# A change to a kernel

A Trainium2 kernel in raw Bass. Each change is traced through the code before it is run; then its result is given, and at the end why.

## The inputs

From the reference program:

~~~python
D_MODEL = 1024
BATCH = 1
SEQ = 512
DEPTH = 4
N_MIXERS = 3
N_A = (DEPTH + 2) // 3
N_B = (DEPTH + 1) // 3
N_C = DEPTH // 3
D_RNN = 1280
A_HEADS = 16
A_HEAD_DIM = D_RNN // A_HEADS
A_CONV = 4
LRU_C = 8.0
D_SGU = D_MODEL
SGU_CHUNK = 128
SGU_GROUPS = 8
SGU_GROUP_DIM = D_SGU // SGU_GROUPS
D_CONV = D_MODEL
C_CONV = 3
D_FF = 4 * D_MODEL
EPS = 1e-6
DEPTH_2 = 1
HEAD_DIM = 64
RWKV_HEADS = 16
RWKV_DIM = RWKV_HEADS * HEAD_DIM
DECAY_LORA = 64
AAA_LORA = 64
GATE_LORA = 160
GN_EPS = HEAD_DIM * 1e-5
RWKV_IN = 3 * RWKV_DIM + DECAY_LORA + AAA_LORA + GATE_LORA
DIL_GROUPS = ((128, 1), (512, 4), (2048, 16))
HEADS_PER_GROUP = 4
ATTN_HEADS = 3 * HEADS_PER_GROUP
ATTN_DIM = ATTN_HEADS * HEAD_DIM
ATTN_OUT_DIM = HEADS_PER_GROUP * HEAD_DIM
IN_SPLITS = (RWKV_DIM, RWKV_DIM, RWKV_DIM, DECAY_LORA, AAA_LORA, GATE_LORA,
             ATTN_DIM, ATTN_DIM, ATTN_DIM, D_MODEL, D_MODEL)
N_IN = RWKV_IN + 3 * ATTN_DIM + 2 * D_MODEL
MEM_LEN = 256
XATTN_HEADS = 4
def setup_inputs(seed=0):
    out = dict(first_inputs(seed))
    for name, value in second_inputs(seed + 1).items():
        if name != "x":
            out[name + "_2"] = value
    return out
def setup_inputs(seed=0):
    import zlib
    import numpy as np
    out = dict(_drawn_inputs(seed))
    spreads = {}
    factors = {'a_gate_a_b': 3.317,
     'norm_mix_g_2': 4.253,
     'a0_2': 4.094,
     'gn_w_2': 8.0,
     'gn_b_2': 8.0,
     'norm_x_g_2': 8.0,
     'norm_mem_g_2': 8.0,
     'norm_ffn_g_2': 11.236,
     'norm_final_g_2': 7.452}
    for name, (base, spread) in spreads.items():
        noise = np.random.default_rng([zlib.crc32(name.encode()), seed]).standard_normal(out[name].shape)
        drawn = base * np.exp(spread * noise) if base else spread * noise
        out[name] = __import__('jax').numpy.asarray(drawn.astype(out[name].dtype))
    for name, factor in factors.items():
        out[name] = (out[name] * factor).astype(out[name].dtype)
    return out
~~~

## The kernel

This version passes the check below. Parts that the changes do not touch are left out, as marked.

~~~python
import math
from contextlib import ExitStack
import concourse.bass as bass
from concourse import mybir
ALU = mybir.AluOpType
ACT = mybir.ActivationFunctionType
AX = mybir.AxisListType
F32 = mybir.dt.float32
F32R = mybir.dt.float32r
P = 128
T = 512
D = 1024
ND = D // P
# ... lines 14 to 20 left out
CH = 64
NC = T // CH
NH2 = 8
# ... lines 24 to 26 left out
class Stage:
    def __init__(self, name, w, groups, upg, kb, col, row0=0, rhs="x", kind="plain", period=None, swap=False,
                 n=T, only1=False, hook=False):
        self.name, self.w, self.groups, self.upg, self.kb, self.col, self.row0 = name, w, groups, upg, kb, col, row0
        self.rhs, self.kind, self.period, self.swap, self.n, self.only1, self.hook = rhs, kind, period, swap, n, only1, hook
class At:
    def __init__(self, st, i, c, half):
        self.j, self.st, self.c, self.i, self.half_i = i + c, st, c, i, half
    def unit(self, s):
        return self.i * self.st.upg + (self.st.u0 + self.c * self.st.upg + s)
    def slot(self, s):
        return (self.st.u0 + self.c * self.st.upg + s) % 2
    def turn(self, s):
        return self.half_i * self.st.upg + (self.st.u0 + self.c * self.st.upg + s) // 2
    def group(self):
        return self.i + (self.st.g0 + self.c)
    def pair(self):
        return (self.st.g0 + self.c) % 2
def run_groups(eng, st, body):
    c = 0
    if st.hook:
        body(At(st, 0, 0, 0), True)
        c = 1
    per = st.period or 2
    n = (st.groups - c) // per if st.loop else 0
    if n >= 2:
        with eng.Fori(0, n) as i:
            for s in range(per):
                body(At(st, i * per, c + s, i * (per // 2)), False)
        c += n * per
    while c < st.groups:
        body(At(st, 0, c, 0), False)
        c += 1
def build(nc, a, out):
    ctx = ExitStack()
    base = nc.sbuf_base
    PERS = (base + 63) // 32 * 32
    used = [PERS]
    def pers(name, shape, dt=F32):
        n = 4
        for s in shape[1:]:
            n *= s
        off = used[0]
        used[0] += (n + 31) // 32 * 32
        return nc.alloc_sbuf_tensor_at(name, shape, dt, offset=off)
# ... lines 72 to 77 stand in the diff
    XH_AT = used[0]
    xh = pers("xh", [P, ND, T], F32R)
    xl = pers("xl", [P, ND, T], F32R)
    ident = pers("ident", [P, P])
    ones = pers("ones", [P, P])
# ... lines 83 to 89 stand in the diff
    prm = [pers(f"prm{i}", [P, P]) for i in range(4)]
    small = pers("small", [P, 64])
    c8 = pers("c8", [P, 2, 2 * NR])
    ARENA = used[0]
    LIMIT = nc.sbuf_top
    def at(name, kib, shape, dt=F32, base_at=None):
        n = 4
        for s in shape[1:]:
            n *= s
        off = (ARENA if base_at is None else base_at) + int(kib * KIB)
        assert base_at is not None or off + n <= LIMIT, (name, off + n, LIMIT)
        return nc.alloc_sbuf_tensor_at(name, shape, dt, offset=off)
# ... lines 102 to 112 left out
    th = at("th", 0, [P, NR, T], base_at=XH_AT)
# ... lines 114 to 139 left out
    AR = at("AR", 0, [P, NC, NH2, 2, CH])
    BT = at("BT", 32, [P, NC, NH2, CH])
    KT = at("KT", 48, [P, NC, NH2, CH])
    VT = at("VT", 64, [P, NH2, T])
    gd = at("gd", 84, [P, 2, T])
    w2a2 = at("w2a2", 88, [P, D])
    wda = at("wda", 92, [P, T])
# ... lines 147 to 156 stand in the diff
    tgti = at("tgti", 30.75, [P, CH], mybir.dt.int32, base_at=XH_AT)
    inta = at("inta", 31, [P, CH], mybir.dt.int32, base_at=XH_AT)
    intb = at("intb", 31.25, [P, CH], mybir.dt.int32, base_at=XH_AT)
    srcf = at("srcf", 31.5, [P, CH], base_at=XH_AT)
    tgtf = at("tgtf", 31.75, [P, CH], base_at=XH_AT)
    gl = at("gl", 0, [P, 16, T], base_at=XH_AT)
# ... lines 163 to 178 left out
    ps = [ctx.enter_context(nc.psum_tensor(f"ps{i}", [P, T], F32)) for i in range(8)]
# ... lines 180 to 185 left out
    units = sem("units_multiplied")
# ... lines 187 to 194 left out
    S = {}
    def s(name):
        if name not in S:
            S[name] = sem(name)
        return S[name]
    stages = {}
    order = []
    count = dict(u=0, g=0, a=0, q=0, t=0, n=0)
    def stage(name, *args, **kw):
        st = Stage(name, *args, **kw)
        st.u0, st.g0, st.a0, st.q0, st.t0, st.n0 = (count[k] for k in "ugaqtn")
        st.norm = (count["q"], count["n"] - 1)
        back = {"x": ND, "h": 16, "y": 5 * st.upg if st.upg == 2 else ND + 2 * (name == "merge"), "m": None}[st.rhs]
        st.need0 = count["t"] - back if (st.hook or st.rhs in "hy") and back else None
        st.s0 = 8 * count["n"]
        st.nosplit = name in ("l3_mlp_down1", "ffn_down1")
        st.loop = st.kind in ("relu", "resid", "fin", "gelu", "sigm", "scale", "gelusq")
# ... lines 212 to 222 left out
        stages[name] = st
# ... lines 224 to 226 left out
        stages[name] = (count["t"], count["a"])
# ... lines 228 to 231 left out
        stages[name] = (count["q"], count["n"], count["a"], count["t"])
# ... lines 233 to 244 left out
    for l in range(4):
# ... lines 246 to 261 left out
        stages[f"l{l}_out"].gain = G_MLP + 8 * l
        mlp(f"l{l}_mlp", a["mlp_w1"][l], a["mlp_w2"][l], G_MIX + 8 * (l + 1) if l < 3 else None)
        if l == 3:
            stages["l3_mlp_down1"].gain = G_FIN
# ... lines 266 to 273 left out
    stage("rkv", w2nd, 12, 1, 8, lambda j: j % 3 * D + j // 3 * 256, kind="rkv")
    tiles_split("ysplit", ND + 2)
    stage("merge", None, 8, 1, None, lin(0), rhs="y", kind="merge")
# ... lines 277 to 287 left out
    def weights(st, j, su):
        if st.kind == "merge":
# ... lines 290 to 292 left out
    def sp_stage(sp, st):
        def body(p, first):
            for su in range(st.upg):
                w, r, kb, c = weights(st, p.j, su)
                src = w.rearrange("(k p) n -> p k n", p=P)[:, r:r + kb, bass.ds(c, 256)]
                sp.wait_ge(lower, p.unit(su) + 1)
                sp.dma_start(raw[:, p.slot(su), 0:kb], src).then_inc(landed[p.slot(su)], 16)
        run_groups(sp, st, body)
    def act_split(act, p, su):
        act.wait_ge(landed[p.slot(su)], p.turn(su) * 16 + 16)
        act.wait_ge(units, p.unit(su) + 1)
        nc.scalar.activation(wh[:, p.slot(su)], raw[:, p.slot(su)], ACT.Copy).then_inc(upper, 1)
    def dve_split(dve, p, su):
        dve.wait_ge(upper, p.unit(su) + 1)
        nc.vector.tensor_tensor(wl[:, p.slot(su)], raw[:, p.slot(su)], wh[:, p.slot(su)],
                                ALU.subtract).then_inc(lower, 1)
# ... lines 309 to 314 stand in the diff
        ops = srcs[st.rhs]
        need = (lambda k: st.need0 + k + 1) if st.need0 is not None else None
        def body(p, first):
            banks = [ps[2 * p.pair()], ps[2 * p.pair() + 1]]
            pe.wait_ge(evac, p.group() * 2 + 2)
            for su in range(st.upg):
                slot = p.slot(su)
                kb = st.kb if st.kind != "merge" else (8, 2)[p.c % 2]
# ... lines 323 to 325 left out
                if st.swap:
                    nt = 4 if st.rhs == "x" else 2
                    for tt in range(nt):
                        bank = banks[tt // (nt // 2)]
                        o = bank[:, tt % (nt // 2) * 256:tt % (nt // 2) * 256 + 256]
                        for k in range(kb):
                            if need and tt == 0 and p.c == 0:
                                pe.wait_ge(split, need(k))
                            for n_, (wt, oi) in enumerate(terms):
                                last = nc.tensor.matmul(o, ops[oi][:, k, tt * P:tt * P + P], wt[:, slot, k],
                                                        start=k == 0 and n_ == 0, stop=k == kb - 1 and n_ == 2)
                    last.then_inc(units, 1)
                    continue
                mts = (1,) if st.kind == "lora" and p.c == 1 else (0, 1)
                for k in range(kb):
                    kk = k0 + k
                    if st.kind == "merge" and p.c % 2:
                        kk = ND + k
                    if need and (p.c < 1 or st.kind == "merge"):
                        pe.wait_ge(split, need(kk))
                    for mt in mts:
                        for n_, (wt, oi) in enumerate(terms):
                            last = nc.tensor.matmul(banks[mt][:, 0:st.n], wt[:, slot, k, mt * P:mt * P + P],
                                                    ops[oi][:, kk, 0:st.n],
                                                    start=k == 0 and su == 0 and n_ == 0,
                                                    stop=k == kb - 1 and su == st.upg - 1 and n_ == 2)
                last.then_inc(units, 1)
            if first:
                pe_norm(pe, st.norm)
            if st.kind == "rkv" and p.c % 3 == 2:
# ... lines 356 to 361 left out
    def act_norm(act, n):
        act.wait_ge(ssum, n[1] + 1)
        nc.scalar.activation(sd[:, 0], ps[4][:], ACT.Sqrt, scale=1.0 / D, bias=small[:, 0:1]).then_inc(rooted, 1)
# ... lines 365 to 368 left out
    def link(ins):
        links[0] += 1
        ins.then_inc(chain, 1)
        nc.vector.wait_ge(chain, links[0])
# ... lines 373 to 376 left out
    def act_stage(act, st, dest=None, fn=None, custom=None):
        def body(p, first):
# ... lines 379 to 383 left out
            for mt in range(2):
# ... lines 385 to 398 left out
                elif st.kind == "gelusq":
                    nc.scalar.activation(dest[:, bass.ds(t, 1)], tmp[:, mt:mt + 1, 0:T], fn).then_inc(acted, 1)
                    act.wait_ge(acted, p.i * 2 + (st.a0 + 2 * p.c + mt + 3))
                    nc.scalar.activation(sq[:, mt:mt + 1], dest[:, bass.ds(t, 1)], ACT.Square).then_inc(squared, 1)
                elif st.kind in ("gelu", "sigm"):
                    nc.scalar.activation(dest[:, bass.ds(t, 1)], tmp[:, mt:mt + 1, 0:T], fn).then_inc(acted, 1)
        run_groups(act, st, body)
    def pool_stage(pool, st):
        if st.kind not in ("relu", "fin", "gelusq"):
            return
        if st.kind in ("fin", "gelusq"):
            pool_norm_start(pool, st.n0)
        def body(p, first):
            for mt in range(2):
# ... lines 413 to 415 left out
                else:
                    pool.wait_ge(squared, p.i * 2 + (st.s0 + 2 * p.c + mt + 1))
                    pool.wait_ge(pooled, p.i * 2 + (st.q0 + 2 * p.c + mt + 1))
                    nc.gpsimd.tensor_tensor(acc[:], acc[:], sq[:, mt], ALU.add).then_inc(pooled, 1)
# ... lines 420 to 424 left out
    def dve_stage(dve, st, dest=None, custom=None):
        def body(p, first):
# ... lines 427 to 429 left out
            dve.wait_ge(units, p.unit(st.upg - 1) + 3)
# ... lines 431 to 444 left out
            elif st.kind in ("resid", "fin"):
                for mt in range(2):
                    xt = x[:, bass.ds(t0 + mt, 1)]
                    nc.vector.tensor_tensor(xt, xt, ps[b + mt][:].rearrange("p (a n) -> p a n", a=1),
                                            ALU.add).then_inc(evac, 1)
# ... lines 450 to 493 left out
    def pool_init(pool):
        pool.sem_inc(lower, 2)
        pool.sem_inc(units, 2)
# ... lines 497 to 502 left out
        nc.gpsimd.memset(small[:, 0:1], EPS).then_inc(made, 1)
        nc.gpsimd.memset(small[:, 1:2], GN_EPS).then_inc(made, 1)
# ... lines 505 to 513 left out
    def pool_squares(pool, norm):
        q0, n = norm[0], norm[1]
        pool_norm_start(pool, n)
        for t in range(ND):
            pool.wait_ge(squared, 8 * n + t + 1)
            pool.wait_ge(pooled, q0 + t + 1)
            nc.gpsimd.tensor_tensor(acc[:], acc[:], sq[:, t % 2], ALU.add).then_inc(pooled, 1)
# ... lines 521 to 534 left out
    def act_resplit(act, norm, g, first):
        q0, n, a0, _ = norm
        for t in range(ND):
            act.wait_ge(s("x_set"), first + t + 1)
            nc.scalar.activation(xh[:, t], x[:, t], ACT.Copy, scale=col(0, g + t)).then_inc(acted, 1)
# ... lines 540 to 557 left out
    def act_init(act):
# ... lines 559 to 561 left out
        nc.scalar.activation(small[:, 24:44], small[:, 4:24], ACT.Exp, scale=-1.0).then_inc(s("lambda_exp"), 1)
    def dve_softplus(dve):
# ... lines 564 to 579 left out
        link(nc.vector.scalar_tensor_tensor(out=q, in0=q, scalar=2.0, in1=z, op0=ALU.mult, op1=ALU.add))
        link(nc.vector.tensor_scalar(z2, q, -8.0, None, ALU.mult))
        link(nc.vector.tensor_scalar(q, q, 8.0, None, ALU.mult))
        nc.vector.tensor_copy(small[:, 4:5], q[:, 0:1]).then_inc(s("c8_ready"), 1)
    alinks = [0]
    def alink(ins):
        alinks[0] += 1
        ins.then_inc(s("scalar_chain"), 1)
        nc.scalar.wait_ge(s("scalar_chain"), alinks[0])
    plinks = [0]
    def plink(ins):
        plinks[0] += 1
        ins.then_inc(s("pool_chain"), 1)
        nc.gpsimd.wait_ge(s("pool_chain"), plinks[0])
    def act_upper(act, name, t, f, src=None, to=None):
        act.wait_ge(s(name + "_y"), src if src is not None else t + 1)
        nc.scalar.activation((yh if to is None else to)[:, t], f, ACT.Copy).then_inc(acted, 1)
    def dve_lower_y(dve, name, t, f):
        dve.wait_ge(acted, stages[name][1] + t + 3)
# ... lines 599 to 626 left out
    def dve_conv4(l):
        n, j = f"l{l}", l // 3
        def custom(p, b):
# ... lines 630 to 632 left out
            for mt in range(2):
# ... lines 634 to 641 left out
                nc.vector.scalar_tensor_tensor(out=xc[:, t], in0=xpad[:, mt, 0:T], scalar=w(0), in1=xc[:, t],
                                               op0=ALU.mult, op1=ALU.add).then_inc(s(n + "_xc"), 1)
# ... lines 644 to 679 left out
    def dve_a(dve, l):
        n = f"l{l}"
        for t in range(NR):
            dve.wait_ge(s(n + "_exp"), t + 1)
            link(nc.vector.tensor_tensor(tmp[:, t % 2, 0:T], ra[:, t], ra[:, t], ALU.mult))
            nc.vector.scalar_tensor_tensor(out=th[:, t], in0=tmp[:, t % 2, 0:T], scalar=1.0, in1=th[:, t],
                                           op0=ALU.add, op1=ALU.mult).then_inc(s(n + "_var"), 1)
# ... lines 687 to 737 left out
    def dve_b(dve, norm):
# ... lines 739 to 743 left out
        dve.wait_ge(acted, stages["l1_u"].a0 + 10)
# ... lines 745 to 808 left out
    def dve_tok(p, b):
        for tt in range(4):
            ins = nc.vector.tensor_scalar(vt[:, tt, p.j * 256:p.j * 256 + 256], ps[b + tt // 2][:, tt % 2 * 256:tt % 2 * 256 + 256],
                                          rscol[:, tt:tt + 1], None, ALU.mult)
            if tt % 2:
                ins.then_inc(evac, 1)
    def pe_rscol(pe):
        pe.wait_ge(evac, stages["q"].g0 * 2 + 6)
# ... lines 817 to 831 left out
    def pe_attn(pe):
        pe.wait_ge(evac, (stages["v"].g0 + 3) * 2 + 4)
# ... lines 834 to 864 left out
    def dve_attn(dve):
        def score(n):
# ... lines 867 to 871 left out
            for g, k0, at_ in segs:
                w = (i + 1 - k0) * P
                x0 = k0 * P + P * (3 - i)
                ins = nc.vector.scalar_tensor_tensor(out=sc[:, n % 2, at_:at_ + w], in0=dist[:, g, x0:x0 + w],
                                                     scalar=-8.0 * slopes[4 * g + h], in1=ps[4 + g][:, 0:w],
                                                     op0=ALU.mult, op1=ALU.add)
            ins.then_inc(s("at_scored"), 1)
# ... lines 879 to 894 left out
    def act_attn(act):
# ... lines 896 to 901 left out
        for n, (h, i) in enumerate(combos):
# ... lines 903 to 908 left out
            for b in range(0, nb, 4):
                m = min(4, nb - b)
                ins = nc.scalar.activation(pt[:, b:b + m], ps[(7, 0, 1)[b // 4]][:, 0:m * P].rearrange("p (a n) -> p a n", n=P), ACT.Copy)
            ins.then_inc(s("at_pt"), 1)
    def act_gates(p):
        act = nc.scalar
        for mt in range(2):
# ... lines 916 to 920 left out
            act.wait_ge(acted, stages["gates"].a0 + t + 3)
            act.dma_start(gate_spill[t], gsp[:, mt]).then_inc(s(f"gate_stored{mt}"), 16)
    def shift(p, b, mt, mu, dest, done=None):
# ... lines 924 to 926 left out
        ins = nc.vector.scalar_tensor_tensor(out=dest, in0=hf[:, mt], scalar=col(3, mu), in1=tmp[:, mt, 1:T + 1],
                                             op0=ALU.mult, op1=ALU.add)
        if done:
            ins.then_inc(s(done), 1)
        else:
            link(ins)
    def dve_lora(p, b):
        if p.j == 0:
            nc.vector.wait_ge(acted, stages["gates"].a0 + 18)
# ... lines 936 to 942 left out
        else:
            nc.vector.memset(small[:, 44:45], 0.0).then_inc(evac, 1)
# ... lines 945 to 972 left out
    def act_pair(act, q):
# ... lines 974 to 987 left out
        act.dma_start(bonus_spill[q], T3).then_inc(s("bonus_stored"), 16)
    def c3(t_):
        return t_.rearrange("p (c n) -> p c n", c=NC)
    def dve_pair(dve, q):
        r, k = rt[:, q % 2], rt[:, 2 + q % 2]
        nc.vector.memset(small[:, 46:47], 0.0).then_inc(s("pair_start"), 1)
        dve.wait_ge(s("pair_gates"), 2 * q + 1)
        if q:
            dve.wait_ge(s("bonus_stored"), 16 * q)
        link(nc.vector.tensor_tensor_scan(T2, rmask[:], T1, 0.0, ALU.mult, ALU.add))
# ... lines 998 to 1002 left out
        link(nc.vector.scalar_tensor_tensor(out=T6, in0=k, scalar=col(2, KKC + q), in1=T1, op0=ALU.mult, op1=ALU.mult))
        link(nc.vector.tensor_tensor(T1, T6, T4, ALU.mult))
        dve.wait_ge(s("pair_exp"), 3 * q + 3)
        nc.vector.scalar_tensor_tensor(out=AR[:, :, q, 0, :], in0=c3(T6), scalar=-1.0, in1=c3(T3), op0=ALU.mult, op1=ALU.mult)
        link(nc.vector.tensor_tensor(BT[:, :, q, :], c3(T1), c3(T2), ALU.mult))
        link(nc.vector.tensor_scalar(T4, T4, -1.0, col(2, KAC + q), ALU.add, ALU.mult))
        link(nc.vector.scalar_tensor_tensor(out=T4, in0=T4, scalar=1.0, in1=k, op0=ALU.add, op1=ALU.mult))
        nc.vector.tensor_tensor(KT[:, :, q, :], c3(T4), c3(T2), ALU.mult)
        nc.vector.tensor_tensor(AR[:, :, q, 1, :], c3(r), c3(T5), ALU.mult)
        link(nc.vector.tensor_copy(PCt[:, :, q:q + 1], c3(T5)[:, :, CH - 1:CH]))
# ... lines 1013 to 1015 left out
        nc.vector.tensor_tensor(T3, ps[7][:], VT[:, q], ALU.mult).then_inc(s("pair_bonus"), 1)
    def dve_rkv(p, b):
# ... lines 1018 to 1021 left out
        for mt in range(2):
            q = 2 * jj + mt
            dest = (rt[:, mt], rt[:, 2 + mt], VT[:, q])[which]
# ... lines 1025 to 1028 left out
            nc.vector.wait_ge(s("k_shifted"), 2 * jj + 2)
        if which == 2:
            dve_pair(nc.vector, 2 * jj)
            dve_pair(nc.vector, 2 * jj + 1)
    def act_rkv(p):
# ... lines 1034 to 1040 stand in the diff
        link(nc.vector.tensor_copy(i64[0:64], ident[0:64, 0:64]))
        link(nc.vector.tensor_copy(i64[64:P], ident[64:P, 64:P]))
        dve.wait_ge(s("token_numbers"), 3)
        link(nc.vector.tensor_tensor(mk[:, 0], srcf[:], tgtf[:], ALU.is_lt))
        link(nc.vector.tensor_tensor(mk[:, 1], srcf[:], tgtf[:], ALU.is_le))
        for l in range(6):
            if l == 5:
                link(nc.vector.tensor_copy(mk[:, 7], mk[:, 0]))
            else:
                link(nc.vector.tensor_scalar(inta[:], srci[:], l + 1, None, ALU.logical_shift_right))
                link(nc.vector.tensor_scalar(intb[:], tgti[:], l + 1, None, ALU.logical_shift_right))
                link(nc.vector.tensor_tensor(mk[:, 2 + l], inta[:], intb[:], ALU.is_equal))
# ... lines 1053 to 1059 stand in the diff
        plink(nc.gpsimd.iota(srci[64:P], pattern=[[0, CH]], base=0, channel_multiplier=1))
        nc.gpsimd.iota(tgti[:], pattern=[[1, CH]], base=0, channel_multiplier=0).then_inc(s("token_numbers"), 1)
        pool.wait_ge(s("token_numbers"), 1)
# ... lines 1063 to 1172 stand in the diff
            cs = slice(q * P, q * P + P)
            if q:
                pe.wait_ge(s("hd_centred"), q)
            mm(ps[4][:], headones[:], VT[:, q], start=True, stop=True).then_inc(s("hd_mean"), 1)
            if q:
                pe.wait_ge(s("ysplit_y"), q)
            mm(ps[6][:], g2s[:, 0, cs], gd[:, 0], start=True, stop=False)
            mm(ps[6][:], g2s[96:P, 1, cs], gd[96:P, 1], start=False, stop=True).then_inc(s("hd_gate"), 1)
# ... lines 1181 to 1186 stand in the diff
            act.wait_ge(s("hd_var"), q + 1)
            act.activation(gns[:, 0], ps[5][:], ACT.Sqrt, scale=1.0 / 64, bias=small[:, 1:2]).then_inc(s("hd_root"), 1)
            act_upper(act, "ysplit", q, VT[:, q])
# ... lines 1190 to 1195 stand in the diff
                .then_inc(s("hd_centred"), 1)
            dve.wait_ge(s("hd_root"), q + 1)
            link(nc.vector.reciprocal(gns[:, 2], gns[:, 0]))
            link(nc.vector.scalar_tensor_tensor(out=VT[:, q], in0=VT[:, q], scalar=col(3, GNW + q), in1=gns[:, 2], op0=ALU.mult, op1=ALU.mult))
            dve.wait_ge(s(f"bonus_back{q % 2}"), 16 * (q // 2 + 1))
            link(nc.vector.scalar_tensor_tensor(out=VT[:, q], in0=VT[:, q], scalar=col(3, GNB + q), in1=bon[:, q % 2], op0=ALU.add, op1=ALU.add))
            dve.wait_ge(s("hd_gate"), q + 1)
            nc.vector.tensor_tensor(VT[:, q], VT[:, q], ps[6][:], ALU.mult).then_inc(s("ysplit_y"), 1)
            dve_lower_y(dve, "ysplit", q, VT[:, q])
        dve.wait_ge(split, stages["ysplit"][0] + ND)
# ... lines 1206 to 1212 stand in the diff
        pool.wait_ge(s("bonus_stored"), 16 * ND)
        for q in range(ND):
            if q >= 2:
                pool.wait_ge(s("ysplit_y"), q - 1)
            pool.dma_start(bon[:, q % 2], bonus_spill[q]).then_inc(s(f"bonus_back{q % 2}"), 16)
# ... lines 1218 to 1222 left out
    def dve_merge(p, b):
# ... lines 1224 to 1226 left out
        for mt in range(2):
# ... lines 1228 to 1230 left out
            else:
# ... lines 1232 to 1235 left out
                dve.tensor_tensor(mg[:, t], mg[:, t], gl[:, t], ALU.add).then_inc(s("msplit_y"), 1)
    def act_msplit(act):
        act.wait_ge(units, stages["merge"].u0 + 10)
# ... lines 1239 to 1256 left out
    def act_mem(act):
# ... lines 1258 to 1261 left out
        act.activation(msq[:, 2:4], msq[:, 0:2], ACT.Sqrt, scale=1.0 / D, bias=small[:, 0:1]).then_inc(s("mem_root"), 1)
        for t in range(ND):
            act.wait_ge(s("mem_turned"), t + 1)
            act.activation(mh[:, t], ps[4 + t % 2][:, 0:MEM], ACT.Copy, scale=col(0, G_MEM + t)).then_inc(s("mem_upper"), 1)
# ... lines 1266 to 1280 left out
    def pe_cross(pe):
        pe.wait_ge(evac, (stages["memv"].g0 + 4) * 2 + 4)
# ... lines 1283 to 1312 left out
    def act_cross(act):
        for n in range(17):
# ... lines 1315 to 1318 left out
            if n and n % 4 == 0:
# ... lines 1320 to 1323 left out
                for t in range(2):
                    act.activation(ptx[:, t], ps[6 + t][:], ACT.Copy).then_inc(s("cx_pt"), 1)
        for t in range(ND):
            act.wait_ge(s("cx_y"), t + 1)
            act.activation(yh[:, t], qx[:, t], ACT.Copy).then_inc(acted, 1)
    def dve_cross(dve):
# ... lines 1330 to 1333 left out
        def top(n):
# ... lines 1335 to 1337 left out
            link(nc.vector.tensor_reduce(stx[:, n % 4:n % 4 + 1], ps[4 + n % 2][:, 0:MEM], AX.X, ALU.max))
# ... lines 1339 to 1349 left out
        for t in range(ND):
            dve.wait_ge(acted, stages["xsplit"][1] + t + 3)
            nc.vector.tensor_tensor(yl[:, t], qx[:, t], yh[:, t], ALU.subtract).then_inc(split, 1)
    def sp_extra(sp, name):
# ... lines 1354 to 1358 left out
        if name == "wq":
            sp.wait_ge(units, stages["wq"].u0 + 2)
            sp_mem(sp)
    def pool_second(pool):
# ... lines 1363 to 1368 stand in the diff
        pool_mlp(pool, "ffn")
    def pe_second(pe):
        pe_norm(pe, MIDPREV)
        pe_stage(pe, G["q"])
# ... lines 1373 to 1378 left out
        pe_stage(pe, G["rkv"])
        pe_chunks(pe)
        pe_heads(pe)
        pe_stage(pe, G["merge"])
# ... lines 1383 to 1392 left out
    def act_second(act):
# ... lines 1394 to 1401 left out
        act_stage(act, G["rkv"], custom=act_rkv)
        act_chunks(act)
        act_heads(act)
        act_stage(act, G["merge"], custom=lambda p: None)
# ... lines 1406 to 1416 left out
    def dve_second(dve):
        dve_mid(dve)
        nc.vector.memset(small[:, 45:46], 0.0).then_inc(s("dist_free"), 1)
# ... lines 1420 to 1428 left out
        nc.vector.memset(small[:, 45:46], 0.0).then_inc(s("rkv_done"), 1)
# ... lines 1430 to 1443 left out
    def pe_final(pe):
        pe_norm(pe, final_norm)
        for c in range(4):
            for half in range(2):
                n_ = 2 * c + half
                if n_ >= 4:
                    pe.wait_ge(s("out_copied"), n_ - 3)
# ... lines 1451 to 1460 left out
    def act_final(act):
        act_norm(act, final_norm)
        for n_ in range(8):
            act.wait_ge(s("out_turned"), n_ + 1)
            nc.scalar.activation(xtok[:, n_ // 2, n_ % 2 * T:n_ % 2 * T + T], ps[4 + n_ % 4][:], ACT.Copy).then_inc(s("out_copied"), 1)
# ... lines 1466 to 1480 left out
        for st in order:
# ... lines 1482 to 1584 left out
~~~

## The check

Each version is built for the chip and then run in the instruction-level simulator with its race detector on. The run must end, and the outputs must be finite and agree with the reference within bounds. A version can fail by a data race, a semaphore race, a deadlock, NaN or inf, wrong values, a read of memory that it has not written, or a refusal by the build. The simulator fills memory that was never written with NaN and refuses most reads of bytes that still belong to an earlier tile.

## Change 1, to the kernel above

~~~diff
--- before.py
+++ after.py
@@ -72,6 +72,7 @@
     def sem(name):
         return ctx.enter_context(nc.semaphore(name))
     raw = pers("raw", [P, 2, 8, 256])
+    WH_AT = used[0]
     wh = pers("wh", [P, 2, 8, 256], F32R)
     wl = pers("wl", [P, 2, 8, 256], F32R)
     x = pers("x", [P, ND, T])
@@ -83,7 +84,9 @@
     headones = pers("headones", [P, P])
     rs = pers("rs", [P, T])
     acc = pers("acc", [P, T])
+    TMP_AT = used[0]
     tmp = pers("tmp", [P, 2, T + 8])
+    HF_AT = used[0]
     hf = pers("hf", [P, 2, T])
     sq = hf
     sd = hf
@@ -147,10 +150,18 @@
     PCt = at("PC", 94, [P, NC, NH2])
     XT_AT = XH_AT - 16 * KIB
     rt = at("rt", 0, [P, 8, T], base_at=XT_AT)
-    names = ["Vt", "Bt", "Kt", "TM", "X", "Z", "Yt", "W0", "U", "ST"]
-    ck = {n_: at("c" + n_, 2 * i_, [P, NH2, CH], base_at=XH_AT) for i_, n_ in enumerate(names)}
-    TLB = at("TLB", 20, [P, NH2, 2, CH], base_at=XH_AT)
-    TLK = at("TLK", 24, [P, NH2, 2, CH], base_at=XH_AT)
+    TLB = [at(f"TLB{i_}", 4 * i_, [P, NH2, 2, CH], base_at=XH_AT) for i_ in range(2)]
+    Z, X, W0, Yt, U, ST, TLK1a, TLK1b = (at(n_, 8 + 2 * i_, [P, NH2, CH], base_at=XH_AT) for i_, n_ in
+                                         enumerate(["Z", "X", "W0", "Yt", "U", "ST", "TLK1a", "TLK1b"]))
+    TLK1 = [TLK1a, TLK1b]
+    Zd = at("Zd", 24, [P, NH2, P], base_at=XH_AT)
+    VS, BS, KS, AS = (at(n_, 4 * i_, [P, NH2, P], base_at=XT_AT) for i_, n_ in enumerate(["VS", "BS", "KS", "AS"]))
+    TM0, TM1, Ytd, Ud, STd, Vtd0, Vtd1, Btd = (at(n_, 4 * i_, [P, NH2, P], base_at=WH_AT) for i_, n_ in
+                                               enumerate(["TM0", "TM1", "Ytd", "Ud", "STd", "Vtd0", "Vtd1", "Btd"]))
+    TM, Vtd = [TM0, TM1], [Vtd0, Vtd1]
+    Ktd = at("Ktd", 88, [P, NH2, P])
+    Vt = [at("Vt0", 92, [P, NH2, CH]), at("Vt1", 0, [P, NH2, CH], base_at=TMP_AT)]
+    TLK0 = at("TLK0", 0, [P, NH2, P], base_at=HF_AT)
     mk = at("mk", 28, [P, 8, CH], base_at=XH_AT)
     i64 = at("i64", 30.25, [P, CH], base_at=XH_AT)
     srci = at("srci", 30.5, [P, CH], mybir.dt.int32, base_at=XH_AT)
@@ -309,6 +320,8 @@
     def split_next(fn, eng, p, st):
         for su in range(st.upg):
             if st is order[-1] and p.c == st.groups - 1 and su == st.upg - 1:
+                return
+            if st.name == "rkv" and p.c == st.groups - 1:
                 return
             fn(eng, p, su + 1)
     def pe_stage(pe, st):
@@ -1034,7 +1047,6 @@
         if p.j % 3 == 2:
             act_pair(nc.scalar, p.j // 3 * 2)
             act_pair(nc.scalar, p.j // 3 * 2 + 1)
-    Vt, Bt, Kt, TM, X, Z, Yt, W0, U, ST = (ck[n_] for n_ in names)
     HP = (slice(0, 64), slice(64, P))
     cols = lambda q: slice(q * CH, q * CH + CH)
     def dve_chunk_masks(dve):
@@ -1053,7 +1065,6 @@
                 link(nc.vector.tensor_tensor(mk[:, 2 + l], mk[:, 2 + l], mk[:, 0], ALU.mult))
         for l in range(5, 0, -1):
             link(nc.vector.tensor_tensor(mk[:, 2 + l], mk[:, 2 + l], mk[:, 1 + l], ALU.subtract))
-        link(nc.vector.memset(ST[:], 0.0))
     def pool_tokens(pool):
         pool.wait_ge(s("rkv_done"), 1)
         plink(nc.gpsimd.iota(srci[0:64], pattern=[[0, CH]], base=0, channel_multiplier=1))
@@ -1063,110 +1074,224 @@
         nc.gpsimd.tensor_copy(srcf[:], srci[:]).then_inc(s("token_numbers"), 1)
         pool.wait_ge(s("token_numbers"), 2)
         nc.gpsimd.tensor_copy(tgtf[:], tgti[:]).then_inc(s("token_numbers"), 1)
-    def each_head(fn):
-        for hp in range(2):
-            for q in range(NH2):
-                last = fn(HP[hp], q)
+    mm = nc.tensor.matmul
+    YB, XB, ZB = 4, 5, 6
+    WB, UB, DSB, OB = 7, 4, 5, 3
+    PB, PK = (0, 1), (2, 3)
+    TURN = (0, 1, 7)
+    def diag(t_, hp):
+        return t_[HP[hp], :, hp * CH:hp * CH + CH]
+    def pairs_of(bank, left, right):
+        for q in range(NH2):
+            last = mm(ps[bank][:, cols(q)], left[:, q], right(q), start=True, stop=True)
         return last
-    mm = nc.tensor.matmul
+    def pe_turn(pe, c, i_):
+        src = (VS, BS, KS)[i_]
+        pe.wait_ge(s("ck_filled"), 4 * c + (3, 1, 2)[i_])
+        pairs_of(TURN[i_], src, lambda q: i64[:]).then_inc(s("ck_turned"), 1)
+    def pe_products(pe, c, src, banks, place, done):
+        pe.wait_ge(s("ck_filled"), 4 * c + place)
+        for q in range(NH2):
+            last = mm(ps[banks[q // 4]][:, q % 4 * P:q % 4 * P + P], src[:, q], AR[:, c, q].rearrange("p a n -> p (a n)"),
+                      start=True, stop=True)
+        last.then_inc(s(done), 1)
     def pe_chunks(pe):
         pe.wait_ge(s("chunk_masks"), 1)
+        pe_products(pe, 0, BS, PB, 1, "ck_bprod")
+        pe_products(pe, 0, KS, PK, 2, "ck_kprod")
+        pe.wait_ge(s("ck_bmasked"), 1)
+        for i_ in range(3):
+            pe_turn(pe, 0, i_)
         for c in range(NC):
-            n = 64 * c
+            b, more = c % 2, c < NC - 1
+            pe.wait_ge(s("ck_t0"), c + 1)
+            pairs_of(ZB, TM[0], lambda q: i64[:]).then_inc(s("ck_xprod"), 1)
+            for l in range(1, 6):
+                pe.wait_ge(s("ck_x"), 5 * c + l)
+                pairs_of(YB, TM[l % 2], lambda q: X[:, q]).then_inc(s("ck_y"), 1)
+                if l == 1:
+                    pe.wait_ge(s("ck_turned_copied"), 3 * c + 3)
+                    pe.wait_ge(s("ck_filled"), 4 * c + 4)
+                    pe.wait_ge(s("ck_kmasked"), c + 1)
+                    pe.wait_ge(s("ck_state"), c + 1)
+                    for q in range(NH2):
+                        mm(ps[WB][:, cols(q)], AS[:, q], ST[:, q], start=True, stop=False)
+                        last = mm(ps[WB][:, cols(q)], TLK0[:, q], Vt[b][:, q], start=False, stop=True)
+                    last.then_inc(s("ck_w0"), 1)
+                if l == 2 and more:
+                    pe_products(pe, c + 1, BS, PB, 1, "ck_bprod")
+                if l == 3 and more:
+                    if c:
+                        pe.wait_ge(s("ck_out"), c)
+                    pe_products(pe, c + 1, KS, PK, 2, "ck_kprod")
+                if l == 4 and more:
+                    pe.wait_ge(s("ck_bmasked"), c + 2)
+                    pe_turn(pe, c + 1, 0)
+                if l == 5 and more:
+                    pe_turn(pe, c + 1, 1)
+                pe.wait_ge(s("ck_y_copied"), 5 * c + l)
+                pe.wait_ge(s("ck_z_diag"), 6 * c + l)
+                if l < 5:
+                    pairs_of(XB, Zd, lambda q: Yt[:, q]).then_inc(s("ck_xprod"), 1)
+                pe.wait_ge(s("ck_y_diag"), 5 * c + l)
+                pairs_of(ZB, Ytd, lambda q: Z[:, q]).then_inc(s("ck_zprod"), 1)
+            pe.wait_ge(s("ck_w0_copied"), c + 1)
+            if more:
+                pe_turn(pe, c + 1, 2)
+            pe.wait_ge(s("ck_z_diag"), 6 * c + 6)
+            pairs_of(UB, Zd, lambda q: W0[:, q]).then_inc(s("ck_u"), 1)
+            pe.wait_ge(s("ck_u_copied"), c + 1)
+            for q in range(NH2):
+                mm(ps[DSB][:, cols(q)], Btd[:, q], U[:, q], start=True, stop=False)
+                last = mm(ps[DSB][:, cols(q)], Ktd[:, q], Vt[b][:, q], start=False, stop=True)
+            last.then_inc(s("ck_ds"), 1)
+            pe.wait_ge(s("ck_u_diag"), c + 1)
             if c:
-                pe.wait_ge(s("ck_turned_copied"), 3 * c)
-                pe.wait_ge(s("ck_out"), c)
-                pe.wait_ge(s("ck_state"), c)
-            for src, bank in ((lambda h, q: VT[h, q, c * CH:c * CH + CH], 4), (lambda h, q: BT[h, c, q], 5), (lambda h, q: KT[h, c, q], 6)):
-                last = each_head(lambda h, q: mm(ps[bank][h, cols(q)], src(h, q), i64[h, :], start=True, stop=True))
-            last.then_inc(s("ck_turned"), 1)
-            for src, bank in ((BT, 0), (KT, 2)):
-                last = each_head(lambda h, q: mm(ps[bank + q // 4][h, q % 4 * P:q % 4 * P + P], src[h, c, q], AR[h, c, q].rearrange("p a n -> p (a n)"),
-                                                 start=True, stop=True))
-            last.then_inc(s("ck_products"), 1)
-            pe.wait_ge(s("ck_level"), 6 * c + 1)
-            each_head(lambda h, q: mm(ps[7][h, cols(q)], TM[h, q], i64[h, :], start=True, stop=True)).then_inc(s("ck_inv"), 1)
-            pe.wait_ge(s("ck_turned_copied"), 3 * c + 3)
-            for l in range(1, 6):
-                pe.wait_ge(s("ck_level"), 6 * c + l + 1)
-                each_head(lambda h, q: mm(ps[4][h, cols(q)], TM[h, q], X[h, q], start=True, stop=True)).then_inc(s("ck_y"), 1)
-                pe.wait_ge(s("ck_y_copied"), 5 * c + l)
-                if l < 5:
-                    each_head(lambda h, q: mm(ps[5][h, cols(q)], Z[h, q], Yt[h, q], start=True, stop=True))
-                each_head(lambda h, q: mm(ps[6][h, cols(q)], Yt[h, q], Z[h, q], start=True, stop=True)).then_inc(s("ck_inv"), 1)
-            pe.wait_ge(s("ck_inverse"), c + 1)
-            for hp in range(2):
-                h = HP[hp]
-                for q in range(NH2):
-                    mm(ps[7][h, cols(q)], AR[h, c, q, 0], ST[h, q], start=True, stop=False)
-                    last = mm(ps[7][h, cols(q)], TLK[h, q, 0], Vt[h, q], start=False, stop=True)
-            last.then_inc(s("ck_w0"), 1)
-            pe.wait_ge(s("ck_w0_copied"), c + 1)
-            each_head(lambda h, q: mm(ps[4][h, cols(q)], Z[h, q], W0[h, q], start=True, stop=True)).then_inc(s("ck_u"), 1)
-            pe.wait_ge(s("ck_u_copied"), c + 1)
-            for hp in range(2):
-                h = HP[hp]
-                for q in range(NH2):
-                    mm(ps[5][h, cols(q)], Bt[h, q], U[h, q], start=True, stop=False)
-                    last = mm(ps[5][h, cols(q)], Kt[h, q], Vt[h, q], start=False, stop=True)
-            last.then_inc(s("ck_ds"), 1)
-            for hp in range(2):
-                h = HP[hp]
-                for q in range(NH2):
-                    mm(ps[6][h, cols(q)], ST[h, q], AR[h, c, q, 1], start=True, stop=False)
-                    mm(ps[6][h, cols(q)], U[h, q], TLB[h, q, 1], start=False, stop=False)
-                    last = mm(ps[6][h, cols(q)], Vt[h, q], TLK[h, q, 1], start=False, stop=True)
+                pe.wait_ge(s("ck_state_diag"), c)
+            if more:
+                pe.wait_ge(s("ck_kmasked"), c + 2)
+            for q in range(NH2):
+                mm(ps[OB][:, cols(q)], STd[:, q], AR[:, c, q, 1], start=True, stop=False)
+                mm(ps[OB][:, cols(q)], Ud[:, q], TLB[b][:, q, 1], start=False, stop=False)
+                last = mm(ps[OB][:, cols(q)], Vtd[b][:, q], TLK1[b][:, q], start=False, stop=True)
             last.then_inc(s("ck_yout"), 1)
         pe.wait_ge(s("ck_out"), NC)
-        pe.wait_ge(s("ck_state"), NC)
+        pe.wait_ge(s("ck_state"), NC + 1)
     def b3(bank, n_=CH):
         return ps[bank][:].rearrange("p (q n) -> p q n", n=n_)
+    def act_diag(dst, src, done):
+        for hp in range(2):
+            ins = nc.scalar.activation(diag(dst, hp), src[HP[hp]], ACT.Copy)
+        ins.then_inc(s(done), 1)
+    def act_turn(act, c, i_):
+        act.wait_ge(s("ck_turned"), 3 * c + i_ + 1)
+        if i_ == 0:
+            act.activation(Vt[c % 2][:], b3(TURN[0]), ACT.Copy)
+        act_diag((Vtd[c % 2], Btd, Ktd)[i_], b3(TURN[i_]), "ck_turned_copied")
     def act_chunks(act):
+        act.wait_ge(s("diagonals_cleared"), 1)
+        for i_ in range(3):
+            act_turn(act, 0, i_)
         for c in range(NC):
-            act.wait_ge(s("ck_turned"), c + 1)
-            if c:
-                act.wait_ge(s("ck_yout"), c)
-            for dst, bank in ((Vt, 4), (Bt, 5), (Kt, 6)):
-                act.activation(dst[:], b3(bank), ACT.Copy).then_inc(s("ck_turned_copied"), 1)
+            act.wait_ge(s("ck_z"), 6 * c + 1)
+            act_diag(Zd, Z, "ck_z_diag")
             for l in range(1, 6):
                 act.wait_ge(s("ck_y"), 5 * c + l)
-                act.activation(Yt[:], b3(4), ACT.Copy).then_inc(s("ck_y_copied"), 1)
-            act.wait_ge(s("ck_w0"), c + 1)
-            act.activation(W0[:], b3(7), ACT.Copy).then_inc(s("ck_w0_copied"), 1)
+                act.activation(Yt[:], b3(YB), ACT.Copy).then_inc(s("ck_y_copied"), 1)
+                act_diag(Ytd, b3(YB), "ck_y_diag")
+                if l == 1:
+                    act.wait_ge(s("ck_w0"), c + 1)
+                    act.activation(W0[:], b3(WB), ACT.Copy).then_inc(s("ck_w0_copied"), 1)
+                if l == 4 and c < NC - 1:
+                    act_turn(act, c + 1, 0)
+                act.wait_ge(s("ck_z"), 6 * c + l + 1)
+                act_diag(Zd, Z, "ck_z_diag")
             act.wait_ge(s("ck_u"), c + 1)
-            act.activation(U[:], b3(4), ACT.Copy).then_inc(s("ck_u_copied"), 1)
+            act.activation(U[:], b3(UB), ACT.Copy).then_inc(s("ck_u_copied"), 1)
+            act_diag(Ud, b3(UB), "ck_u_diag")
+            act.wait_ge(s("ck_ds"), c + 1)
+            if c < NC - 1:
+                act_turn(act, c + 1, 1)
+                act_turn(act, c + 1, 2)
             act.wait_ge(s("ck_yout"), c + 1)
-            act.activation(VT[:, :, c * CH:c * CH + CH], b3(6), ACT.Copy).then_inc(s("ck_out"), 1)
+            act.activation(VT[:, :, c * CH:c * CH + CH], b3(OB), ACT.Copy).then_inc(s("ck_out"), 1)
     def dve_chunks(dve):
         dve_chunk_masks(dve)
+        nc.vector.memset(ST[:], 0.0).then_inc(s("ck_state"), 1)
         nc.vector.memset(small[:, 44:45], 0.0).then_inc(s("chunk_masks"), 1)
-        bc = lambda m, n_: m.unsqueeze(1).to_broadcast([P, n_, CH])
+        dve.wait_ge(s("bonus_stored"), 16 * ND)
+        dve.wait_ge(s("diagonals_cleared"), 1)
+        bc = lambda m, n_: m.unsqueeze(1).to_broadcast([m.shape[0], n_, CH])
         pair = mk[:, 0:2].unsqueeze(1).to_broadcast([P, 4, 2, CH])
+        def blocks(bank, h):
+            return ps[bank][h].rearrange("p (q a n) -> p q a n", q=4, a=2)
+        def masked_b(c):
+            dve.wait_ge(s("ck_bprod"), c + 1)
+            if c >= 2:
+                dve.wait_ge(s("ck_yout"), c - 1)
+            for g in range(2):
+                ins = nc.vector.tensor_tensor(TLB[c % 2][:, 4 * g:4 * g + 4], blocks(PB[g], slice(0, P)), pair, ALU.mult)
+            ins.then_inc(s("ck_bmasked"), 1)
+        def masked_k(c):
+            dve.wait_ge(s("ck_kprod"), c + 1)
+            if c:
+                dve.wait_ge(s("ck_w0"), c)
+            for g in range(2):
+                nc.vector.tensor_tensor(TLK1[c % 2][:, 4 * g:4 * g + 4], blocks(PK[g], slice(0, P))[:, :, 1], bc(mk[:, 1], 4), ALU.mult)
+                for hp, h in enumerate(HP):
+                    ins = nc.vector.tensor_tensor(diag(TLK0, hp)[:, 4 * g:4 * g + 4], blocks(PK[g], h)[:, :, 0], bc(mk[h, 0], 4), ALU.mult)
+            ins.then_inc(s("ck_kmasked"), 1)
+        def level(c, l):
+            for hp, h in enumerate(HP):
+                ins = nc.vector.tensor_tensor(diag(TM[l % 2], hp), TLB[c % 2][h, :, 0], bc(mk[h, 2 + l], NH2), ALU.mult)
+            return ins
+        def start(c):
+            if c:
+                dve.wait_ge(s("ck_u"), c)
+            link(nc.vector.tensor_tensor(Z[:], TLB[c % 2][:, :, 0], bc(mk[:, 2], NH2), ALU.mult))
+            nc.vector.tensor_tensor(Z[:], Z[:], bc(i64[:], NH2), ALU.add).then_inc(s("ck_z"), 1)
+        masked_b(0)
+        dve.wait_ge(s("ck_bmasked"), 1)
+        level(0, 0).then_inc(s("ck_t0"), 1)
+        masked_k(0)
+        level(0, 1)
+        start(0)
         for c in range(NC):
-            dve.wait_ge(s("ck_products"), c + 1)
-            if c:
-                dve.wait_ge(s("ck_yout"), c)
-            for dst, bank in ((TLB, 0), (TLK, 2)):
-                for hf_ in range(2):
-                    ins = nc.vector.tensor_tensor(dst[:, 4 * hf_:4 * hf_ + 4], ps[bank + hf_][:].rearrange("p (q a n) -> p q a n", q=4, a=2),
-                                                  pair, ALU.mult)
-                link(ins)
-            link(nc.vector.tensor_tensor(TM[:], TLB[:, :, 0], bc(mk[:, 2], NH2), ALU.mult))
-            nc.vector.tensor_tensor(Z[:], TM[:], bc(i64[:], NH2), ALU.add).then_inc(s("ck_level"), 1)
-            dve.wait_ge(s("ck_inv"), 6 * c + 1)
-            link(nc.vector.tensor_tensor(X[:], b3(7), bc(i64[:], NH2), ALU.add))
+            more = c < NC - 1
+            dve.wait_ge(s("ck_xprod"), 5 * c + 1)
+            nc.vector.tensor_tensor(X[:], b3(ZB), bc(i64[:], NH2), ALU.add).then_inc(s("ck_x"), 1)
             for l in range(1, 6):
-                nc.vector.tensor_tensor(TM[:], TLB[:, :, 0], bc(mk[:, 2 + l], NH2), ALU.mult).then_inc(s("ck_level"), 1)
-                dve.wait_ge(s("ck_inv"), 6 * c + l + 1)
                 if l < 5:
-                    nc.vector.tensor_tensor(X[:], X[:], b3(5), ALU.add)
-                    link(nc.vector.tensor_tensor(Z[:], Z[:], b3(6), ALU.add))
-                else:
-                    nc.vector.tensor_tensor(Z[:], Z[:], b3(6), ALU.add).then_inc(s("ck_inverse"), 1)
-            dve.wait_ge(s("ck_yout"), c + 1)
-            link(nc.vector.tensor_tensor(ST[:], ST[:], b3(5), ALU.add))
+                    level(c, l + 1)
+                    dve.wait_ge(s("ck_xprod"), 5 * c + l + 1)
+                    nc.vector.tensor_tensor(X[:], X[:], b3(XB), ALU.add).then_inc(s("ck_x"), 1)
+                elif more:
+                    level(c + 1, 0).then_inc(s("ck_t0"), 1)
+                dve.wait_ge(s("ck_zprod"), 5 * c + l)
+                nc.vector.tensor_tensor(Z[:], Z[:], b3(ZB), ALU.add).then_inc(s("ck_z"), 1)
+                if l == 2 and more:
+                    masked_b(c + 1)
+                if l == 3 and more:
+                    masked_k(c + 1)
+            if more:
+                level(c + 1, 1)
+                start(c + 1)
+            dve.wait_ge(s("ck_ds"), c + 1)
+            link(nc.vector.tensor_tensor(ST[:], ST[:], b3(DSB), ALU.add))
             nc.vector.tensor_tensor(ST[:], ST[:], PCt[:, c, :].unsqueeze(2).to_broadcast([P, NH2, CH]), ALU.mult)\
                 .then_inc(s("ck_state"), 1)
+            if more:
+                dve.wait_ge(s("ck_yout"), c + 1)
+                dve.wait_ge(s("ck_state"), c + 2)
+                for hp in range(2):
+                    ins = nc.vector.tensor_copy(diag(STd, hp), ST[HP[hp]])
+                ins.then_inc(s("ck_state_diag"), 1)
+    def pool_fill(pool, dst, src):
+        for hp, h in enumerate(HP):
+            ins = nc.gpsimd.tensor_copy(diag(dst, hp), src(h))
+        ins.then_inc(s("ck_filled"), 1)
+    def pool_chunks(pool):
+        pool.wait_ge(s("bonus_stored"), 16 * ND)
+        pool.wait_ge(units, stages["merge"].u0 + 2)
+        for t_ in (BS, KS, VS, AS, Btd, Ktd, Vtd[0], Vtd[1], TM[0], TM[1], TLK0, Zd, Ytd, Ud, STd):
+            plink(nc.gpsimd.memset(t_[:], 0.0))
+        nc.gpsimd.memset(small[:, 47:48], 0.0).then_inc(s("diagonals_cleared"), 1)
+        pool.wait_ge(s("diagonals_cleared"), 1)
+        pool_fill(pool, BS, lambda h: BT[h, 0])
+        pool_fill(pool, KS, lambda h: KT[h, 0])
+        pool_fill(pool, VS, lambda h: VT[h, :, 0:CH])
+        for c in range(NC):
+            if c:
+                pool.wait_ge(s("ck_w0"), c)
+            pool_fill(pool, AS, lambda h: AR[h, c, :, 0])
+            if c < NC - 1:
+                n = c + 1
+                pool.wait_ge(s("ck_turned"), 3 * c + 2)
+                pool_fill(pool, BS, lambda h: BT[h, n])
+                pool.wait_ge(s("ck_turned"), 3 * c + 3)
+                pool_fill(pool, KS, lambda h: KT[h, n])
+                pool_fill(pool, VS, lambda h: VT[h, :, n * CH:n * CH + CH])
+        pool.wait_ge(s("ck_filled"), 4 * NC)
     def pe_heads(pe):
         pe.wait_ge(s("g2_landed"), 32)
         for q in range(ND):
@@ -1181,6 +1306,7 @@
             pe.wait_ge(s("hd_squared"), q + 1)
             mm(ps[5][:], headones[:], gns[:, 1], start=True, stop=True).then_inc(s("hd_var"), 1)
     def act_heads(act):
+        act_split(act, At(stages["merge"], 0, 0, 0), 0)
         for q in range(ND):
             act.wait_ge(s("hd_centred"), q + 1)
             act.activation(gns[:, 1], VT[:, q], ACT.Square).then_inc(s("hd_squared"), 1)
@@ -1190,6 +1316,7 @@
         for h in range(2):
             act.activation(yh[:, ND + h], ya[:, h], ACT.Copy).then_inc(acted, 1)
     def dve_heads(dve):
+        dve_split(dve, At(stages["merge"], 0, 0, 0), 0)
         for q in range(ND):
             dve.wait_ge(s("hd_mean"), q + 1)
             nc.vector.scalar_tensor_tensor(out=VT[:, q], in0=ps[4][:], scalar=-1.0 / 64, in1=VT[:, q], op0=ALU.mult, op1=ALU.add)\
@@ -1206,7 +1333,7 @@
         for h in range(2):
             dve_lower_y(dve, "ysplit", ND + h, ya[:, h])
     def pool_heads(pool):
-        pool.wait_ge(s("ck_state"), NC)
+        pool.wait_ge(s("ck_state"), NC + 1)
         pool.wait_ge(s("ck_out"), NC)
         pool.dma_start(g2s[:, 0], a["g2_2"][0, 0:P]).then_inc(s("g2_landed"), 16)
         pool.dma_start(g2s[96:P, 1], a["g2_2"][0, P:P + 32]).then_inc(s("g2_landed"), 16)
@@ -1363,6 +1490,7 @@
         pool_squares(pool, G["mid"])
         pool_dist(pool)
         pool_tokens(pool)
+        pool_chunks(pool)
         pool_heads(pool)
         pool_stage(pool, G["out2"])
         pool_stage(pool, G["xo"])
~~~

### Trace

1. Hunks in order.
- WH_AT, TMP_AT and HF_AT record the offsets of `wh`, `tmp` and `hf`.
- The chunk tiles move. TLB (two), Z, X, W0, Yt, U, ST, TLK1 (two) and Zd go in XH. VS, BS, KS, AS go in `x`. TM (two), Ytd, Ud, STd, Vtd (two), Btd go over `wh`/`wl`. Ktd and Vt0 go at arena 88 and 92, Vt1 over `tmp`, TLK0 over `hf`.
- `split_next` skips the split after the last rkv group.
- The ST memset moves and now increments `ck_state`.
- PE, ACT and DVE chunk code is rewritten, and `pool_chunks` is new.
- The heads gain the merge unit 0 split, and `pool_heads` waits for NC + 1.

2. Bytes. `wh` and `wl` are 2·8·256·4 = 16 KiB each, together 32 KiB, and eight [P,8,128] tiles of 4 KiB fill exactly that. VS..AS fill the 16 KiB of `rt`. XH holds TLB at 0–8, eight 2 KiB tiles at 8–24 and Zd at 24–28, with `mk` at 28. Vt1 needs 2048 of `tmp`'s 4160 bytes, and TLK0 needs 4096 of `hf`'s 4096. Ktd takes 88–92, Vt0 92–94, and PCt starts at 94. Nothing overlaps inside the set.

3. Are the old tenants gone when Pool clears? It waits for `bonus_stored` at 16·ND and `units` at `merge.u0 + 2`. Pool seeds `units` with 2, so that value means every rkv unit was multiplied and `wh`/`wl` are free. `pool_tokens` has waited for `rkv_done`, after DVE's last use of `tmp`, `hf`, `rt`. The stored bonus covers T3's DMA. The w2a2 and wda readers are in left-out lines, but `pair_gates` precedes DVE's last pair work.

4. Does merge unit 0 still get split once? The skipped call was rkv c=11, su+1=1, i.e. unit merge.u0. `At(stages["merge"], 0, 0, 0)` gives the same unit, slot and turn. SP's load of that unit needs only earlier `lower` counts, so no cycle. ACT writes `wh` after waiting for `ck_yout` NC. By then PE has read TM, Ytd, Ud and Vtd. DVE writes `wl` after `upper`, which follows that.

5. Fill counts. Pool increments run BS0=1, KS0=2, VS0=3, AS0=4, BS1=5, KS1=6, VS1=7, AS1=8, last AS7=32. PE waits 4c+1, 4c+2, 4c+3 and 4c+4, which match. BS is refilled after `ck_turned` 3c+2, when both its readers are done; KS after 3c+3; VS was read at 3c+1; AS waits for `ck_w0` c. Each fill is two copies and only the second increments. The Trainium skill's GPSIMD page says completion needs all eight cores, idle ones included, so the first copy is covered. The memsets are chained by `plink`, and `diagonals_cleared` is waited for before fills.

6. Algebra. With block-diagonal left operands, BS[:,q]ᵀ·i64 gives Bᵀ in each half, as the two half matmuls did. `pairs_of(XB, Zd, Yt)` is ZᵀYt, `pairs_of(ZB, Ytd, Z)` is YtᵀZ, and U is ZᵀW0. The output sum uses STd, Ud and Vtd. STd is zero at c=0, like ST. Level masks: `level(c,0)` uses mk 2 and `level(c,l)` uses 2+l, as before. Broadcasts use `m.shape[0]`, 64 for half masks, matching [64,8,64] and [64,4,64].

7. Inner counts, c=0. `ck_x` is 1 after the first X, then l+1. `ck_z` is 1 from `start`, then l+1. PE at l waits `ck_x` l and `ck_z_diag` l. `ck_xprod` rises 5 per chunk (t0 and l=1..4), `ck_zprod` 5, `ck_y_copied` and `ck_y_diag` 5, `ck_z_diag` 6. At c=3 the waits are 15+l and 18+l, and at c=7 35+l and 42+l. All agree. `ck_turned` and its copy count go 1..3, then 4, 5, 6, matching 3c+i+1.

8. Can TM be overwritten under PE? DVE at l writes TM[(l+1)%2], last read by Y at l-1, and has waited for `ck_zprod` 5c+l-1. For l=1 the reader is the t0 product, covered by `ck_xprod` 5c+1. `level(c+1,1)` follows the zprod of l=5.

9. Same-engine reads on DVE. Does `level` read TLB too soon? For c=0 there is `wait_ge(s("ck_bmasked"), 1)`. Later, PE waits for `ck_bmasked` c+2 at l=4 before its zprod, and DVE waits for that zprod before `level(c+1,0)`. Z's and X's updates go through PE waits on `ck_z_diag` and `ck_x`. `start` links its first write. The STd copy waits for `ck_state` c+2.

10. Banks.
- 0/1: products of c+1 at l=2 follow `ck_turned_copied` 3c+3; turns at l=4 and 5 follow `ck_bmasked` c+2.
- 2/3: K products follow `ck_kmasked` c+1 and `ck_out` c. The output in bank 3 follows `ck_kmasked` c+2.
- At c=7 there is no explicit `ck_out` wait before bank 3 is written. Can ACT still be reading chunk 6's output? PE has waited for `ck_y_copied` 36 and later, which ACT reaches after that read in its strict FIFO. Ordered.
- 4: U follows `ck_y_diag`, the next Y follows `ck_u_diag`.
- 5: DS follows `ck_x` 5c+5, the next XB follows `ck_state` c+2.
- 6: t0 follows `ck_z_diag` 6c+6, and the first zprod follows `ck_x`.
- 7: W follows the turn copies, and turn 2 follows `ck_w0_copied`.

11. Remaining reuse. Zd and Z are rewritten for c+1 after `ck_u`. Btd and Ktd are rewritten after `ck_ds` c+1. Vt/Vtd[(c+1)%2] is written at l=4 after ACT waited for `ck_yout` c. TLB and TLK1 of c-2 are freed by `ck_yout` c-1, and TLK0 by `ck_w0` c. VS reads columns of chunk c+1 while ACT writes columns of chunk c, so the bytes differ.

12. Deadlock? In chunk c, PE's W at l=1 needs AS filled, K masked at c-1's l=3, and the state. DVE updates the state after `ck_ds`, before its `ck_yout` wait. ACT blocks on `ck_w0` only after delivering `ck_y_diag`. At l=4 ACT waits for turn 0, which PE issues before waiting for y_copied. DVE's `start(c+1)` waits for `ck_u`, which needs only its own `ck_z` 6c+6. No cycle at c=0, 3 or 7.

13. Legality. Pool touches only SBUF, every DVE pair of SBUF inputs starts on the same half, and DVE takes one PSUM tensor at most. Each accumulation over q closes before the next `start=True` in that bank, so the bank-wide bit clear described in the Trainium skill's PSUM page harms nothing. Each new semaphore is incremented by one engine.

14. Forecast: no fault found in printed lines. The riskiest new access is Pool's clearing of tiles over `wh`, `wl`, `hf` and `rt`, closed by the `bonus_stored` and `units` waits. Left-out lines that touch `x`, `tmp` or `hf` during chunks remain the doubt, a race being the likeliest form. A pass is expected.

Verdict before the run: it passes the check (chance of passing: 83 in 100).

### Result

The version passed the check.

## Why change 1 passed

A near version failed with a data race:

~~~text
RaceCondition: Serialization hazard (Pool instruction with Q7 core 4 writing SBUF partitions 64-79 then Pool instruction with Q7 core 0 writing SBUF partitions 64-79): the earlier instruction is Pool instruction #446 and engine Pool is only synchronized with Pool instructions through #445 when the current instruction issues; two Q7 cores both reading, or both writing, the same 16 SBUF partitions at the same time can corrupt data and hang the Pool engine (seen on trn2 hardware). Make the Pool engine wait for the earlier instruction's completion before it issues the current one.
Earlier instruction:
[cut]
~~~

From that version to this one:

~~~diff
--- before.py
+++ after.py
@@ -1147,5 +1147,6 @@
             last.then_inc(s("ck_ds"), 1)
             pe.wait_ge(s("ck_u_diag"), c + 1)
-            pe.wait_ge(s("ck_state_diag"), c + 1)
+            if c:
+                pe.wait_ge(s("ck_state_diag"), c)
             if more:
                 pe.wait_ge(s("ck_kmasked"), c + 2)
@@ -1276,4 +1277,5 @@
             plink(nc.gpsimd.memset(t_[:], 0.0))
         nc.gpsimd.memset(small[:, 47:48], 0.0).then_inc(s("diagonals_cleared"), 1)
+        pool.wait_ge(s("diagonals_cleared"), 1)
         pool_fill(pool, BS, lambda h: BT[h, 0])
         pool_fill(pool, KS, lambda h: KT[h, 0])
@@ -1290,4 +1292,5 @@
                 pool_fill(pool, KS, lambda h: KT[h, n])
                 pool_fill(pool, VS, lambda h: VT[h, :, n * CH:n * CH + CH])
+        pool.wait_ge(s("ck_filled"), 4 * NC)
     def pe_heads(pe):
         pe.wait_ge(s("g2_landed"), 32)
~~~

The weakest place is the first Pool fill. `pool_chunks` clears whole tiles, then `pool_fill` writes halves starting at partition 0 and at partition 64. Q7 cores are counted from the operand's start. A full-height memset therefore puts core 4 on partitions 64-79, while the `HP[1]` copy puts core 0 there.

The near version lacked `pool.wait_ge(s("diagonals_cleared"), 1)`. Its message names core 4 then core 0 on 64-79, with Pool synchronized only through #445. The earlier instruction, #446, is likely `nc.gpsimd.memset(small[:, 47:48], 0.0)`, since the memsets before it are each awaited by `plink`. The later one is likely the second copy of the first fill. The message supplies the rule, and the addresses need not overlap for it to bite.

Inside the fills, both halves use cores 0-3, each on partitions no other core takes. At the tail, `pool.wait_ge(s("ck_filled"), 4 * NC)` waits for 32 fills before full-height Pool work (effect alone: not run).

The other edit removes a cycle. Waiting for `ck_state_diag` at `c + 1` before the output product needs an STd copy that itself waits for `ck_yout` at `c + 1` (deadlock not run). Waiting for `c` needs at most 7, and seven copies are made.

On a chip. No chip run of this version is shown, and a pass in the simulator leaves that open.

The trace in hindsight. The forecast was right. Step 5 touched the deciding line, "`diagonals_cleared` is waited for before fills", but gave no reason in terms of Q7 cores. The final `ck_filled` wait and the `ck_state_diag` order were never examined. Step 12 is false in "which needs only its own `ck_z` 6c+6": `ck_u` also needs ACT's `ck_z_diag` 6c+6, `ck_w0_copied` c+1 and, before the last chunk, KS fill 4(c+1)+2; no cycle results. Step 3 rested partly on left-out lines for w2a2 and wda. The pass settles, for the simulator, the doubt about left-out users of `x`, `tmp` and `hf`.

To carry over. When Pool work switches between operands starting at partition 0 over all 128 partitions and operands starting at partition 64, both read or both written, map the Q7 cores from each start and find a Pool wait or an explicit Pool drain at every such switch, even where the bytes are disjoint. For a diagonal copy made after an output, check that the output's wait asks for the previous chunk's copy.
